# A change to a kernel

A Trainium2 kernel in raw Bass. Each change is traced through the code before it is run; then its result is given, and at the end why.

## The inputs

From the reference program:

~~~python
D_MODEL = 2048
BATCH = 1
SEQ = 256
DEPTH = 1
D_MIX = D_MODEL
D_LRU = D_MIX // 2
D_RWKV = D_MIX - D_LRU
LRU_HEADS = 8
LRU_HEAD_DIM = D_LRU // LRU_HEADS
CONV_WIDTH = 4
LRU_C = 8.0
RWKV_HEAD_DIM = 64
RWKV_HEADS = D_RWKV // RWKV_HEAD_DIM
DECAY_LORA = 64
AAA_LORA = 64
GATE_LORA = 160
RWKV_COLS = 3 * D_RWKV + DECAY_LORA + AAA_LORA + GATE_LORA
IN_COLS = 2 * D_LRU + RWKV_COLS
PEER_HEADS = 8
PEER_NKEYS = 128
PEER_EXPERTS = PEER_NKEYS * PEER_NKEYS
PEER_DQ = 256
PEER_DHALF = PEER_DQ // 2
PEER_TOPK = 16
PEER_BLOCK = 128
NORM_EPS = 1e-6
GN_EPS = 64e-5
kernel_name = "hybrid_rglru_rwkv7_peer"
~~~

The reference program's inputs, by name, type and shape:

~~~text
x: float32 [1, 256, 2048]
norm1_g: float32 [1, 2048]
w_in: float32 [1, 2048, 5408]
conv_w: float32 [1, 4, 1024]
conv_b: float32 [1, 1024]
lru_wa: float32 [1, 8, 128, 128]
lru_ba: float32 [1, 1024]
lru_wi: float32 [1, 8, 128, 128]
lru_bi: float32 [1, 1024]
lru_lambda: float32 [1, 1024]
rwkv_mu: float32 [1, 3360]
rwkv_w0: float32 [1, 1024]
rwkv_w2: float32 [1, 64, 1024]
rwkv_a0: float32 [1, 1024]
rwkv_a2: float32 [1, 64, 1024]
rwkv_g2: float32 [1, 160, 1024]
rwkv_k_k: float32 [1, 1024]
rwkv_k_a: float32 [1, 1024]
rwkv_r_k: float32 [1, 16, 64]
rwkv_lnx_w: float32 [1, 1024]
rwkv_lnx_b: float32 [1, 1024]
w_out: float32 [1, 2048, 2048]
norm2_g: float32 [1, 2048]
peer_wq: float32 [1, 2048, 2048]
peer_keys: float32 [1, 8, 2, 128, 128]
peer_u: float32 [1, 16384, 2048]
peer_v: float32 [1, 16384, 2048]
normf_g: float32 [2048]
~~~

## The kernel

This version passes the check below. Parts that the changes do not touch are left out, as marked.

~~~python
from contextlib import ExitStack
import numpy as np
import concourse.bass as bass
from concourse import mybir
F32 = mybir.dt.float32
F32R = mybir.dt.float32r
U32 = mybir.dt.uint32
BF16 = mybir.dt.bfloat16
ALU = mybir.AluOpType
ACT = mybir.ActivationFunctionType
AX_X = mybir.AxisListType.X
P = 128
SEQ = 256
NT2 = SEQ // P
D = 2048
KC = D // P
PIECE = 1024
# ... lines 18 to 22 left out
NKEY = 128
HEADS = 8
TOPK = 16
NR = 5
# ... lines 27 to 30 left out
COLS = {}
# ... lines 32 to 46 left out
ORDER = w_in_order()
N_IN = len(ORDER)
N_OUT = KC
# ... lines 50 to 71 stand in the diff
RWKV_JOBS = ["zw", "za", "gate", "ss", "kb", "bsum", "vt", "bt", "kt",
             "m1_0", "m2_0", "m1_2", "m2_2", "m3_0", "m1_1", "m2_1", "m1_3", "m2_3", "m3_1"]
for _lv in range(1, 6):
# ... lines 75 to 108 left out
    for name, i, bank in names:
# ... lines 110 to 112 left out
PLAN = psum_plan()
def full_counts():
    counts, out = [0] * 8, {}
    for (name, i), (bank, _) in PLAN.items():
# ... lines 117 to 121 left out
def hybrid_layer_kernel(nc, a, out):
    ctx = ExitStack()
    with ctx:
        sems = {}
        def sem(name):
            if name not in sems:
                sems[name] = ctx.enter_context(nc.semaphore(name))
            return sems[name]
        base = [16512]
        def at(name, shape, dt, offset):
            return nc.alloc_sbuf_tensor_at(name, shape, dt, offset=offset)
        def place(name, shape, dt=F32):
# ... lines 134 to 138 left out
        raw = [place(f"raw{i}", [P, PIECE]) for i in range(NR)]
        lo = [at(f"lo{i}", [P, PIECE], F32R, raw_at + 4 * PIECE * i) for i in range(NR)]
        hi = [place(f"hi{i}", [P, PIECE], F32R) for i in range(NR)]
        hT_at = base[0]
        hT_hi = place("hT_hi", [P, KC, SEQ], F32R)
        hT_lo = place("hT_lo", [P, KC, SEQ], F32R)
        cols_at = base[0]
        cols = place("cols", [P, NCOL])
        ident = place("ident", [P, P])
        iota = place("iota", [P, P])
        scal = place("scal", [P, 64])
        idx_at = base[0]
        idxT = place("idxT", [P, 3, SEQ])
        xpad = at("xpad", [P, SEQ + 3], F32, idx_at + 1024)
        diag = [at(f"diag{i}", [P, P], F32, idx_at + o) for i, o in enumerate((448, 2080))]
        mshift_at = base[0]
        mshift = [place(f"mshift{i}", [P, 1 + SEQ]) for i in range(2)]
        ARENA = (base[0] + 31) // 32 * 32
        ARENA_F = 32768
        end = ARENA + 4 * ARENA_F
        identb = at("identb", [P, P], BF16, end)
        assert end + 256 <= nc.sbuf_usable_end, (end, nc.sbuf_usable_end)
# ... lines 161 to 167 stand in the diff
            f[0] += int(np.prod(shape[1:]))
            return t
        masks = nx("masks", [P, N_MASK, P])
# ... lines 171 to 226 left out
        TK = TOPK_TILE * SEQ
        qT = [ar(f"qT{i}", TK + i * SEQ, [P, SEQ]) for i in range(2)]
        tk_s = ar("tk_s", TK + 512, [P, P])
# ... lines 230 to 235 left out
        sif = ar("sif", TK + 1280, [P, NT2, 2, HEADS, TOPK])
        abf = ar("abf", TK + 1792, [P, NT2, 2, HEADS, TOPK])
        best = ar("best", TK + 2304, [P, NT2, HEADS, TOPK])
        sel = ar("sel", TK + 2560, [P, NT2, 3, HEADS * TOPK])
# ... lines 240 to 263 stand in the diff
        hi_done, lo_done, mm_done = sem("hi_done"), sem("lo_done"), sem("mm_done")
        block = ctx.enter_context(nc.Block())
        def col(name, i=0, n=1):
            first = COLS[name][0] + i
            return cols[:, first:first + n]
        def colr(name):
            return col(name, 0, COLS[name][1])
# ... lines 271 to 276 stand in the diff
            return ps[:, PLAN[name, i][0]]
        def freed(name, i):
            return free[PLAN[name, i][0]]
        def wait_full(eng, name, i):
            b, n = PLAN[name, i]
            if name == "tile":
                eng.wait_ge(mm_done, 2 * i + 2)
            else:
                eng.wait_ge(full[b], FULLS[name, i])
        def wait_free(eng, name, i):
            b, n = PLAN[name, i]
            if n:
                eng.wait_ge(free[b], n)
        def wait_read(eng, name, i):
            b, n = PLAN[name, i]
            eng.wait_ge(free[b], n + 1)
        def wait_raw(eng, n, it=0, step=2 * NR):
            eng.wait_ge(raw_in[n % NR], it * (16 * step // NR) + 16 * (n // NR + 1))
        def wait_slot(eng, n, it=0, step=2 * NR):
            eng.wait_ge(mm_done, it * step + (n - NR + 1))
        def dest(t):
            kind, c = ORDER[t]
# ... lines 299 to 302 left out
        def _(sync):
# ... lines 304 to 306 left out
            def load(n, src):
                if n >= NR:
                    sync.wait_ge(mm_done, n - NR + 1)
                sync.dma_start(raw[n % NR][:, :], src).then_inc(raw_in[n % NR], 16)
            for n in range(2 * N_IN):
                load(n, a["w_in"][n // 2, n % 2])
            for c in range(N_OUT):
                ch = (c + CT) % KC
                for half in range(2):
                    load(2 * (T_OUT + c) + half,
                         a["w_out"][ch * P:(ch + 1) * P, half * PIECE:(half + 1) * PIECE])
# ... lines 318 to 348 stand in the diff
                sync.wait_ge(sem("y_done"), q + 1)
                sync.dma_start(outv[:, q // 2, part], xr[:, q // 2, part]).then_inc(sem("out_sent"), 16)
            sync.wait_ge(sem("out_sent"), 64)
        @block.gpsimd
        def _(pool):
            pool.dma_start(ident[:, :], a["consts"][:, 0:P]).then_inc(sem("ident_in"), 16)
# ... lines 355 to 368 left out
            pool.dma_start(iota[:, :], a["consts"][:, P:2 * P]).then_inc(sem("iota_in"), 16)
            for n in range(N_POOL):
                pool.wait_ge(hi_done, n + 1)
                nc.gpsimd.tensor_tensor(lo[n % NR][:, :], raw[n % NR][:, :],
                                        hi[n % NR][:, :].bitcast(F32), ALU.subtract).then_inc(lo_done, 1)
# ... lines 374 to 377 left out
                wait_read(pool, "out", i)
            pool.dma_start(keysT[:, :, :], a["keys"]).then_inc(sem("keys_in"), 16)
# ... lines 380 to 427 stand in the diff
                ins.then_inc(sem(name), 1)
                act.wait_ge(sem(name), value)
            def hi_piece(n, it=0, step=2 * NR):
                wait_raw(act, n, it, step)
                if n >= NR:
                    wait_slot(act, n, it, step)
                nc.scalar.activation(hi[n % NR][:, :], raw[n % NR][:, :], ACT.Copy).then_inc(hi_done, 1)
            def norm_root(i):
                act.wait_ge(sem("ssq_done"), i + 1)
                nc.scalar.activation(sd, ssq, ACT.Sqrt, scale=1.0 / D, bias=eps_c).then_inc(
                    sem("sd_done"), 1)
            def squares(x, sq_out, wait_sum):
                for q, (t, j) in enumerate(SUM_ORDER):
                    wait_sum(q, t, j)
                    nc.scalar.activation(sq_out[:, q], x[:, t, j * 512:(j + 1) * 512], ACT.Square,
                                         accum_out=ssq8[:, 4 * t + j:4 * t + j + 1]).then_inc(
# ... lines 444 to 454 left out
            nc.scalar.activation(x_sq[:, 1], x_sb[:, 1], ACT.Square,
                                 accum_out=ssq[:, 1:2]).then_inc(sem("square1_done"), 1)
# ... lines 457 to 482 left out
            def tile(t):
                hi_piece(2 * t + 2)
                hi_piece(2 * t + 3)
                if t:
                    result(t - 1)
# ... lines 488 to 581 left out
            for c in range(CT):
                ins = nc.scalar.activation(lt[:, c], lr[:, c], ACT.Tanh, scale=psp[:, c:c + 1],
                                           bias=psp[:, c:c + 1])
# ... lines 585 to 590 left out
            nc.scalar.activation(yL_hi[:, :, :], lt[:, :, :], ACT.Copy).then_inc(sem("yL_hi"), 1)
# ... lines 592 to 596 left out
            def scores_out(t):
                wait_full(act, "sub", t)
                nc.scalar.activation(sub[:, :, t, :], bank("sub", t)[:, 0:2 * P].rearrange(
                    "p (a b) -> p a b", a=2), ACT.Copy).then_inc(freed("sub", t), 1)
            for t in range(N_Q):
# ... lines 602 to 606 left out
                nc.scalar.activation(qT[t % 2][:, :], bank("tile", T_Q + t)[:, 0:SEQ], ACT.Copy).then_inc(
                    freed("tile", T_Q + t), 1)
# ... lines 609 to 667 stand in the diff
        @block.vector
        def _(dve):
            chain = [0]
            V = nc.vector
            def link(ins):
                chain[0] += 1
                ins.then_inc(sem("dve_chain"), 1)
                dve.wait_ge(sem("dve_chain"), chain[0])
            def mark(ins, name, value):
                ins.then_inc(sem(name), 1)
                dve.wait_ge(sem(name), value)
            def out_of(ins, name, i):
                ins.then_inc(freed(name, i), 1)
                wait_read(dve, name, i)
            def lo_piece(n, it=0, step=2 * NR):
                dve.wait_ge(hi_done, it * step + (n + 1))
                V.tensor_tensor(lo[n % NR][:, :], raw[n % NR][:, :], hi[n % NR][:, :].bitcast(F32),
                                ALU.subtract).then_inc(lo_done, 1)
            def ts(o, i, s1, s2, op0, op1=None):
                return V.tensor_scalar(o, i, s1, s2, op0, op1) if op1 is not None else \
                    V.tensor_scalar(o, i, s1, None, op0)
            def stt(o, i0, s, i1, op0, op1):
                return V.scalar_tensor_tensor(out=o, in0=i0, scalar=s, in1=i1, op0=op0, op1=op1)
# ... lines 691 to 758 left out
            def tile(t):
                if t:
                    result(t - 1)
# ... lines 762 to 962 left out
            steps = [step for t in range(NT2) for h in range(HEADS) for step in head_steps(h, t)]
# ... lines 964 to 970 left out
            steps = []
# ... lines 972 to 976 left out
            steps.append(lambda: dve.sem_inc(sem("best_sub"), 1))
            for t in range(NT2):
                for p in range(2):
# ... lines 980 to 986 left out
                    def keys(t=t, p=p):
                        o4 = oneh[:, :, :].rearrange("p (h k) a -> p h k a", h=HEADS)
                        link(V.tensor_tensor(
                            o4, o4, sif[:, t, p].unsqueeze(2).broadcast_to([P, HEADS, TOPK, TOPK]),
                            ALU.mult))
# ... lines 992 to 997 stand in the diff
                    link(V.tensor_reduce(sm[:, t], best[:, t], AX_X, ALU.add))
                    link(V.reciprocal(sm[:, t], sm[:, t]))
                    link(V.tensor_tensor(
                        sel[:, t, 2].rearrange("p (h k) -> p h k", h=HEADS), best[:, t],
                        sm[:, t].unsqueeze(2).broadcast_to([P, HEADS, TOPK]), ALU.mult))
                dve.sem_inc(sem("sel_done"), 1)
            dve.wait_ge(sem("iota_in"), 16)
            last = 2 * (T_U + U_FIRST) + 2
            while steps:
                lo_piece(piece)
                if piece % 2:
                    steps.pop(0)()
                piece += 1
            assert U_EXP <= piece // 2 - T_U + 2 and piece + 4 <= last, (piece // 2 - T_U, last)
            for n in range(piece, last):
# ... lines 1013 to 1109 stand in the diff
            link(V.reciprocal(rs, sd))
            for q in range(4):
                part = slice((q % 2) * PIECE, (q % 2 + 1) * PIECE)
# ... lines 1113 to 1115 left out
        def _(pe):
            def mm(o, lhsT, rhs, start, stop):
                return nc.tensor.matmul(o, lhsT, rhs, start=start, stop=stop, skip_group_check=True)
            def project(n, o, turning=None):
# ... lines 1120 to 1129 left out
            def tile(t, turning=None, pieces=(0, 1)):
                if 0 in pieces:
                    wait_free(pe, "tile", t)
                for n in (2 * t + q for q in pieces):
                    pe.wait_ge(lo_done, n + 1)
                    project(n, bank("tile", t)[:, 0:SEQ], turning)
            def rows_out(n, act_hi, act_lo, banks, start, stop):
                for t in range(NT2):
                    ah, al = (x[:, t * P:(t + 1) * P] for x in (act_hi, act_lo))
                    for w, lhsT, s, e in ((hi[n % NR], ah, start, False), (lo[n % NR], ah, False, False),
                                          (hi[n % NR], al, False, stop)):
                        for j in range(2):
                            ins = mm(banks(t, j), lhsT, w[:, j * 512:(j + 1) * 512], s, e)
                ins.then_inc(mm_done, 1)
# ... lines 1144 to 1370 left out
            def key_scores(t):
# ... lines 1372 to 1377 left out
                ins.then_inc(full[PLAN["sub", t][0]], 1)
            for t in range(N_Q):
                tile(T_Q + t, turning=None if t else "x2")
# ... lines 1381 to 1460 stand in the diff
    same = (t // CHUNK) == (s // CHUNK)
    def pairs(lv):
# ... lines 1463 to 1469 left out
    parts = [eye, np.broadcast_to(s, (P, P))] + masks + [reset.reshape(P, -1)]
# ... lines 1471 to 1488 left out
    for t, (kind, c) in enumerate(ORDER):
        first = starts[kind] + c * P
        part = w_in[:, first:first + P]
# ... lines 1492 to 1500 left out
        "peer_u": _tiles(i["peer_u"][0].T), "peer_v": i["peer_v"][0].reshape(NKEY, NKEY, D),
# ... lines 1502 to 1518 left out
~~~

## The check

Each version is built for the chip and then run in the instruction-level simulator with its race detector on. The run must end, and the outputs must be finite and agree with the reference within bounds. A version can fail by a data race, a semaphore race, a deadlock, NaN or inf, wrong values, a read of memory that it has not written, or a refusal by the build. The simulator fills memory that was never written with NaN and refuses most reads of bytes that still belong to an earlier tile. The race detector takes semaphore waits and drains, with what follows from them, as order. Queue order serves between TensorE's matmuls and transposes, except in the row-tile case below; on another engine it does not order a compute instruction's write after an earlier compute instruction's read, whatever the distance. It also counts as data races, when nothing orders them, two engines on one PSUM bank and 32-partition quadrant, reads included; two matmuls from different row tiles of one tiling mode into one bank and quadrant; and two Pool instructions in which different Q7 cores both read or both write the same 16 partitions, the cores being counted from each operand's start partition. A wait on an engine's compute instruction covers its earlier compute instructions. Most reads of SBUF or PSUM bytes last written under another tensor's name are refused, padding included.

## Change 1, to the kernel above

~~~diff
--- before.py
+++ after.py
@@ -50,22 +50,28 @@
 N_Q = KC
 N_U = NKEY
 N_V = NKEY
+N_QUAD = NKEY // 4
 T_OUT = N_IN
 T_Q = T_OUT + N_OUT
 T_U = T_Q + N_Q
 T_V = T_U + N_U
 N_MASK = 10
 N_POOL = 2 * T_OUT + 11
-TOPK_TILE = 95
+TOPK_TILE = 96
 ROOM = [{0, 1, 2, 3, 4, 6, 7, 8, 9}] * 3 + [{2, 3, 4, 6, 7, 8, 9}]
 SUM_ORDER = [(t, 2 * half + j) for half in range(2) for t in range(NT2) for j in range(2)]
 U_EXP = 50
 U_FIRST = 65
-I_EARLY = 64
-N_LATE = NKEY - I_EARLY
-N_G2 = SEQ // 2
-N_G4 = SEQ // 4
-LATE_BANK = {-1: 5, 0: 4, 1: 5, 2: 6, 3: 7, 4: 5}
+DD = 1536
+DS = D - DD
+N_V_COLS = (PIECE, DD - PIECE)
+TOK4 = 4
+N_TOK4 = SEQ // TOK4
+S_LAG = 8
+BC_TOK = 16
+N_BC = SEQ // BC_TOK
+N_GATHER = 6
+PICKS = HEADS * TOPK
 SHIFTED = [t for t, (kind, _) in enumerate(ORDER) if kind in ("lora", "r", "k", "v")]
 MU = {t: {"r": 0, "k": CT, "v": 2 * CT, "lora": 3 * CT}[ORDER[t][0]] + ORDER[t][1] for t in SHIFTED}
 MARKS = [range(9, 18), range(18, 27), range(27, 36), range(36, N_IN)]
@@ -161,7 +167,7 @@
         def ar(name, first, shape, dt=F32):
             assert first + int(np.prod(shape[1:])) <= ARENA_F, name
             return at(name, shape, dt, ARENA + 4 * first)
-        actg = ar("actg", 0, [P, NKEY, SEQ])
+        Zq = ar("Zq", 0, [P, N_QUAD, SEQ, 4])
         f = [0]
         def nx(name, shape, dt=F32):
             t = ar(name, f[0], shape, dt)
@@ -240,24 +246,32 @@
         sm = ar("sm", TK + 3328, [P, NT2, HEADS])
         sub = ar("sub", TK + 4096, [P, NT2, 2 * HEADS, P])
         oneh = ar("oneh", TK + 4096, [P, HEADS * TOPK, TOPK])
-        assert nc.sbuf_usable_end - end >= 768
-        parts = at("parts", [P, 3, SEQ], BF16, mshift_at)
-        oneI = [at(f"oneI{i}", [P, 2, I_EARLY], BF16, mshift_at + 1536 + 256 * i) for i in range(2)]
-        oneJ = [at(f"oneJ{i}", [P, 2, P], BF16, idx_at + 2048 + 512 * i) for i in range(2)]
-        oneG = [at(f"oneG{i}", [P, 2, 3, I_EARLY], BF16, o) for i, o in enumerate((cols_at, end))]
-        rest = ar("rest", TK, [P, SEQ])
-        oneJ4 = [at(f"oneJ4_{i}", [P, 4, P], BF16, hT_at + 1024 * i) for i in range(3)]
-        oneI4 = [at(f"oneI4_{i}", [P, 4, NKEY - I_EARLY], BF16, hT_at + 3072 + 512 * i)
-                 for i in range(3)]
-        oneG4 = [at(f"oneG4_{i}", [P, 4, 3, NKEY - I_EARLY], BF16, hT_at + 4608 + 1536 * i)
-                 for i in range(3)]
-        a_hi = [at(f"a_hi{i}", [P, SEQ], F32R, hT_at + 9728 + 1024 * i) for i in range(NR)]
-        a_lo = [at(f"a_lo{i}", [P, SEQ], F32R, hT_at + 14848 + 1024 * i) for i in range(NR)]
+        jrow = ar("jrow", TK + 3584, [P, NT2, PICKS], BF16)
+        rowf = ar("rowf", TK + 3712, [P, NT2, PICKS])
+        row_ids = at("row_ids", [P, NT2, PICKS], U32, mshift_at)
+        wgt = at("wgt", [P, SEQ], F32, mshift_at + 1024)
+        oneJT = [at(f"oneJT{i}", [P, TOK4, P], F32, hT_at + 2048 * i) for i in range(3)]
+        oneJ = [at(f"oneJ{i}", [P, TOK4, P], F32, hT_at + 6144 + 2048 * i) for i in range(3)]
+        oneG = [at(f"oneG{i}", [P, TOK4, P], F32, hT_at + 12288 + 2048 * i) for i in range(3)]
+        jcast = [at(f"jcast{i}", [P, BC_TOK, P], BF16, hT_at + 18432 + 4096 * i) for i in range(2)]
+        wT = at("wT", [P, NT2, PICKS], F32, hT_at + 26624)
+        got = [at(f"got{i}", [P, DS], F32, hT_at + o)
+               for i, o in enumerate((27648, 29696, 18432, 20480, 22528, 24576))]
+        a_hi = [at(f"a_hi{i}", [P, 4, SEQ], F32R, hT_at + 4096 * i) for i in range(2)]
+        a_lo = [at(f"a_lo{i}", [P, 4, SEQ], F32R, hT_at + 8192 + 4096 * i) for i in range(2)]
         xr = ar("xr", 0, [P, NT2, D])
         gf = ar("gf", 4096, [P, D])
         xr_sq = ar("xr_sq", 6144, [P, 8, 512])
         ps = ctx.enter_context(nc.psum_tensor("ps", [P, 8, 512], F32))
+        jrow_dram = nc.dram_tensor("jrow_spill", (SEQ, PICKS), BF16, kind="Internal").ap()
         x2_dram = nc.dram_tensor("x2_spill", (P, NT2 * D), F32, kind="Internal").ap()
+        iota_ps = ps[:, 5, 0:P]
+        def pick_bank(g):
+            return ps[:, g % 2]
+        def gate_bank(g):
+            return ps[:, 2 + g % 3]
+        def sum_bank(t):
+            return ps[:, 6 + t]
         full = [sem(f"bank_full{i}") for i in range(8)]
         free = [sem(f"bank_free{i}") for i in range(8)]
         raw_in = [sem(f"raw_in{i}") for i in range(NR)]
@@ -271,6 +285,7 @@
         rs, ssq, sd = scal[:, 0:2], scal[:, 2:4], scal[:, 4:6]
         hw0, ha0, hba, hbi, nsp = (scal[:, 6 + 8 * i:14 + 8 * i] for i in range(5))
         eps_c, gneps_c, ssq8 = scal[:, 46:47], scal[:, 47:48], scal[:, 48:56]
+        minus_p, one_c = scal[:, 56:57], scal[:, 57:58]
         omu, oka, psp = idxT[:, 0, 0:27], idxT[:, 0, 32:40], idxT[:, 0, 40:48]
         sp = [idxT[:, 0, 48 + 8 * i:56 + 8 * i] for i in range(7)]
         def bank(name, i):
@@ -318,31 +333,15 @@
             for t in range(N_Q):
                 for half in range(2):
                     load(2 * (T_Q + t) + half, a["wq"][t, half])
-            def load_in_loop(n, src, it, step):
-                wait_slot(sync, n, it, step)
-                sync.dma_start(raw[n % NR][:, :], src).then_inc(raw_in[n % NR], 16)
-            def u_load(it, tiles=NR):
-                for q in range(2 * tiles):
-                    load_in_loop(2 * T_U + q, a["peer_u"][it * NR + q // 2, q % 2], it, 2 * NR)
-            def v_row(i, half):
-                return a["peer_v"][i, :, half * PIECE:(half + 1) * PIECE]
-            with sync.Fori(0, N_U // NR) as it:
-                u_load(it)
-            u_load(N_U // NR, N_U % NR)
-            for half in range(2):
-                first = 2 * T_V + half * I_EARLY
-                with sync.Fori(0, I_EARLY // NR) as it:
-                    for b in range(NR):
-                        load_in_loop(first + b, v_row(it * NR + b, half), it, NR)
-                for i in range(I_EARLY // NR * NR, I_EARLY):
-                    load(first + i, v_row(i, half))
-            first = 2 * (T_V + I_EARLY)
-            with sync.Fori(0, N_LATE // NR) as it:
-                for q in range(2 * NR):
-                    load_in_loop(first + q, v_row(it * NR + (I_EARLY + q // 2), q % 2), it, 2 * NR)
-            for i in range(N_LATE // NR * NR, N_LATE):
+            for t in range(N_U):
                 for half in range(2):
-                    load(first + 2 * i + half, v_row(I_EARLY + i, half))
+                    load(2 * (T_U + t) + half, a["peer_u"][t, half])
+            for i in range(N_V):
+                for half, first in enumerate((0, PIECE)):
+                    n, w = 2 * (T_V + i) + half, N_V_COLS[half]
+                    sync.wait_ge(mm_done, n - NR + 1)
+                    sync.dma_start(raw[n % NR][:, 0:w], a["peer_v"][i, :, first:first + w]).then_inc(
+                        raw_in[n % NR], 16)
             outv = out.rearrange("o (t p) d -> p (o t) d", p=P)
             for q in range(4):
                 part = slice((q % 2) * PIECE, (q % 2 + 1) * PIECE)
@@ -380,48 +379,62 @@
             pool.dma_start(x2_dram, x2[:, :, :].rearrange("p t d -> p (t d)")).then_inc(
                 sem("x2_out"), 16)
             pool.wait_ge(sem("x2_out"), 16)
-            def scaled(made, used, tok, count, one_i, one_g):
-                pool.wait_ge(sem("onehots_made"), made)
-                if used is not None:
-                    pool.wait_ge(sem("gates_made"), used)
-                shape = [P, count, 3, I_EARLY]
-                nc.gpsimd.tensor_tensor(
-                    one_g[:, :, :, :], one_i[:, :, :].unsqueeze(2).broadcast_to(shape),
-                    parts[:, :, bass.ds(tok, count)].rearrange("p k t -> p t k").unsqueeze(
-                        3).broadcast_to(shape), ALU.mult).then_inc(sem("gates_scaled"), 1)
-            def early_scaled(it, r):
-                early = isinstance(it, int) and it * (2 * NR) + (r - 2 * U_FIRST) < 2
-                scaled(it * (2 * NR) + (r - 2 * U_FIRST + 1),
-                       None if early else it * (2 * NR) + (r - 2 * U_FIRST - 1),
-                       it * (4 * NR) + (2 * r - 4 * U_FIRST), 2, oneI[r % 2], oneG[r % 2])
-            def late_scaled(it, b):
-                early = isinstance(it, int) and it * NR + b < 2
-                scaled(it * NR + (N_G2 + b + 1), None if early else it * NR + (N_G2 + b - 1),
-                       it * (4 * NR) + 4 * b, 4, oneI4[b % 3], oneG4[b % 3])
-            for r in range(2 * NR):
-                early_scaled(U_FIRST // NR, r)
-            with pool.Fori(U_FIRST // NR + 1, N_U // NR) as it:
-                for r in range(2 * NR):
-                    early_scaled(it, r)
-            for r in range(2 * (N_U % NR) + 2):
-                early_scaled(N_U // NR, r)
-            for b in range(NR):
-                late_scaled(0, b)
-            with pool.Fori(1, I_EARLY // NR) as it:
-                for b in range(NR):
-                    late_scaled(it, b)
-            for b in range(I_EARLY % NR):
-                late_scaled(I_EARLY // NR, b)
+            for t in range(NT2):
+                pool.wait_ge(sem("jrow_made"), t + 1)
+                pool.dma_start(jrow_dram[t * P:(t + 1) * P], jrow[:, t]).then_inc(sem("jrow_out"), 16)
+            def cast_rows(c):
+                if c < 2:
+                    pool.wait_ge(mm_done, 2 * T_V)
+                else:
+                    pool.wait_ge(sem("oneJT_made"), TOK4 * (c - 1))
+                pool.dma_start(jcast[c % 2][:, :, :].rearrange("p t e -> p (t e)"),
+                               jrow_dram[c * BC_TOK:(c + 1) * BC_TOK].rearrange(
+                                   "t e -> (t e)").partition_broadcast(P)).then_inc(
+                    sem(f"jcast_in{c % 2}"), 16)
+            def one_hot_j(g):
+                if g >= 3:
+                    pool.wait_ge(sem("gates_made"), g - 2)
+                for k in range(TOK4):
+                    tok = TOK4 * g + k
+                    ins = nc.gpsimd.tensor_scalar(oneJ[g % 3][:, k], iota[:, :], idxT[:, 1, tok:tok + 1],
+                                                  None, ALU.is_equal)
+                ins.then_inc(sem("oneJ_made"), 1)
+            v_rows = a["peer_v"].rearrange("i j (q d) -> (i j q) d", d=DS)
+            def gather(k):
+                t, e = k // PICKS, k % PICKS
+                if k >= N_GATHER:
+                    pool.wait_ge(sem("picks_used"), k - N_GATHER + 1)
+                pool.indirect_dma_start(
+                    out=got[k % N_GATHER][:, :], out_offset=None, in_=v_rows,
+                    in_offset=bass.IndirectOffsetOnAxis(ap=row_ids[:, t, e:e + 1], axis=0)).then_inc(
+                    sem(f"got_in{k % N_GATHER}"), 16)
+            pool.wait_ge(sem("jrow_out"), 32)
+            for i in range(3):
+                wait_read(pool, "idx", i)
+            pool.wait_ge(sem("rows_made"), 1)
+            for c in range(3):
+                cast_rows(c)
+            gather(0)
+            gather(1)
+            for g in range(N_TOK4):
+                if g >= 2 and (g + 10) % 4 == 0 and (g + 10) // 4 < N_BC:
+                    cast_rows((g + 10) // 4)
+                one_hot_j(g)
+            pool.wait_ge(sem("oneJT_made"), N_TOK4)
             xr_flat = xr[:, :, :].rearrange("p t d -> p (t d)")
-            for q in range(8):
-                pool.wait_ge(sem("alo_done"), 2 * I_EARLY + 2 + 4 * q)
-                pool.dma_start(xr_flat[:, q * 512:(q + 1) * 512],
-                               x2_dram[:, q * 512:(q + 1) * 512]).then_inc(sem("xr_in"), 16)
-            for q in range(4):
-                pool.wait_ge(sem("alo_done"), 2 * I_EARLY + 34 + 4 * q)
-                pool.dma_start(gf[:, q * 512:(q + 1) * 512],
-                               a["normf_g"][q * 512:(q + 1) * 512].partition_broadcast(P)).then_inc(
-                    sem("gf_in"), 16)
+            for k in range(2, NT2 * PICKS):
+                gather(k)
+                if k >= 128 and k % 8 == 0 and k < 192:
+                    q = (k - 128) // 8
+                    pool.wait_ge(sem("alo_done"), q // 2 + 1)
+                    pool.dma_start(xr_flat[:, q * 512:(q + 1) * 512],
+                                   x2_dram[:, q * 512:(q + 1) * 512]).then_inc(sem("xr_in"), 16)
+                if k >= 192 and k % 8 == 0 and k < 224:
+                    q = (k - 192) // 8
+                    pool.wait_ge(sem("alo_done"), 6)
+                    pool.dma_start(gf[:, q * 512:(q + 1) * 512],
+                                   a["normf_g"][q * 512:(q + 1) * 512].partition_broadcast(P)).then_inc(
+                        sem("gf_in"), 16)
         @block.scalar
         def _(act):
             def mark(ins, name, value):
@@ -609,59 +622,84 @@
             scores_out(N_Q - 2)
             scores_out(N_Q - 1)
             act.wait_ge(sem("x2_out"), 16)
-            def u_gelu(it, b):
-                act.wait_ge(mm_done, it * (2 * NR) + 2 * (T_U + b + 1))
+            def scores_in(i):
+                wait_full(act, "tile", T_U + i)
+                nc.scalar.activation(Zq[:, i // 4, :, i % 4], bank("tile", T_U + i)[:, 0:SEQ],
+                                     ACT.Copy).then_inc(freed("tile", T_U + i), 1)
+            for i in range(N_U):
+                if i < N_U - 1:
+                    hi_piece(2 * (T_U + i) + 2)
+                    hi_piece(2 * (T_U + i) + 3)
+                if i == TOPK_TILE:
+                    act.wait_ge(sem("jrow_out"), 32)
+                    act.wait_ge(sem("rows_made"), 1)
+                if i:
+                    scores_in(i - 1)
+                if i == U_EXP:
+                    act.wait_ge(sem("best_sub"), 1)
+                    nc.scalar.activation(best[:, :, :, :], best[:, :, :, :], ACT.Exp).then_inc(
+                        sem("best_exp"), 1)
+                if i == U_FIRST:
+                    for q in range(3):
+                        wait_full(act, "idx", q)
+                        nc.scalar.activation(idxT[:, q], bank("idx", q)[:, 0:SEQ], ACT.Copy).then_inc(
+                            freed("idx", q), 1)
+            scores_in(N_U - 1)
+            def v_hi(n):
+                w = N_V_COLS[n % 2]
+                wait_raw(act, n)
+                wait_slot(act, n)
+                nc.scalar.activation(hi[n % NR][:, 0:w], raw[n % NR][:, 0:w], ACT.Copy).then_inc(hi_done, 1)
+            def one_hot_jt(g):
+                c = g // 4
+                act.wait_ge(sem(f"jcast_in{c % 2}"), 16 * (c // 2 + 1))
+                if g >= 3:
+                    act.wait_ge(sem("picks_out"), g - 2)
+                tok = slice(TOK4 * (g % 4), TOK4 * (g % 4) + TOK4)
+                nc.scalar.activation(oneJT[g % 3][:, :, :], jcast[c % 2][:, tok], ACT.Abs,
+                                     bias=minus_p).then_inc(sem("far_made"), 1)
+                act.wait_ge(sem("far_made"), g + 1)
+                nc.scalar.activation(oneJT[g % 3][:, :, :], oneJT[g % 3][:, :, :], ACT.Relu, scale=-1.0,
+                                     bias=one_c).then_inc(sem("oneJT_made"), 1)
+            def gates_in(g):
+                act.wait_ge(sem("gates_made"), g + 1)
                 nc.scalar.activation(
-                    actg[:, bass.ds(it * NR + b, 1), :].rearrange("p a b -> p (a b)"),
-                    ps[:, b % NR, 0:SEQ], ACT.Gelu_apprx_tanh).then_inc(free[b % NR], 1)
-            def u_body(it, first=False, tiles=NR):
-                for b in range(tiles):
-                    hi_piece(2 * (T_U + b) + 2, it)
-                    hi_piece(2 * (T_U + b) + 3, it)
-                    if not (first and b == 0):
-                        u_gelu(it, b - 1)
-            u_body(0, True)
-            with act.Fori(1, U_EXP // NR) as it:
-                u_body(it)
-            act.wait_ge(sem("best_sub"), 1)
-            nc.scalar.activation(best[:, :, :, :], best[:, :, :, :], ACT.Exp).then_inc(
-                sem("best_exp"), 1)
-            with act.Fori(U_EXP // NR, U_FIRST // NR) as it:
-                u_body(it)
-            for i in range(3):
-                wait_full(act, "idx", i)
-                nc.scalar.activation(idxT[:, i], bank("idx", i)[:, 0:SEQ], ACT.Copy).then_inc(
-                    freed("idx", i), 1)
-            with act.Fori(U_FIRST // NR, N_U // NR) as it:
-                u_body(it)
-            u_body(N_U // NR, tiles=N_U % NR)
-            u_gelu(N_U // NR, N_U % NR - 1)
-            def act_hi(k, i, it=0):
-                nc.scalar.activation(a_hi[k % NR][:, :], actg[:, bass.ds(it * NR + i, 1), :].rearrange(
-                    "p a b -> p (a b)"), ACT.Copy).then_inc(sem("ahi_done"), 1)
-            act.wait_ge(sem("gates_used"), N_G2)
-            act_hi(0, 0)
-            for half in range(2):
-                first, k = 2 * T_V + half * I_EARLY, half * I_EARLY
-                with act.Fori(0, I_EARLY // NR) as it:
-                    for b in range(NR):
-                        hi_piece(first + b + 2, it, NR)
-                        act_hi(k + b + 1, b + 1, it)
-                for i in range(I_EARLY // NR * NR, I_EARLY):
-                    hi_piece(first + i + 2)
-                    if half == 1 and i == I_EARLY - 1:
-                        act.wait_ge(sem("gates_used"), N_G2 + N_G4)
-                    act_hi(k + i + 1, 0 if half == 0 and i == I_EARLY - 1 else i + 1)
-            first, k = 2 * (T_V + I_EARLY), 2 * I_EARLY
-            with act.Fori(0, N_LATE // NR) as it:
-                for b in range(NR):
-                    hi_piece(first + 2 * b + 2, it)
-                    hi_piece(first + 2 * b + 3, it)
-                    act_hi(k + b + 1, I_EARLY + b + 1, it)
-            for i in range(N_LATE // NR * NR, N_LATE - 1):
-                hi_piece(first + 2 * i + 2)
-                hi_piece(first + 2 * i + 3)
-                act_hi(k + i + 1, I_EARLY + i + 1)
+                    Zq[:, :, TOK4 * g:TOK4 * g + TOK4, :].rearrange("p q t k -> p t q k"),
+                    gate_bank(g).rearrange("p (t q k) -> p t q k", t=TOK4, k=4), ACT.Copy).then_inc(
+                    sem("gates_placed"), 1)
+            def weights_turned(t):
+                act.wait_ge(sem("wT_out"), t + 1)
+                nc.scalar.activation(wT[:, t], sum_bank(t)[:, 0:P], ACT.Copy).then_inc(
+                    sem("wT_in"), 1)
+            for s in range(N_TOK4 + S_LAG + 1):
+                if s < N_TOK4:
+                    one_hot_jt(s)
+                if s % 4 == 1 and 5 <= s <= N_TOK4 + 1:
+                    b = (s - 5) // 4
+                    act.wait_ge(sem("picks_summed"), 4 * b + 4)
+                    nc.scalar.activation(wgt[:, 16 * b:16 * b + 16], wgt[:, 16 * b:16 * b + 16],
+                                         ACT.Gelu_apprx_tanh).then_inc(sem("gelu_done"), 1)
+                if s > S_LAG:
+                    gates_in(s - S_LAG - 1)
+                if s == 44:
+                    weights_turned(0)
+                if 30 <= s < 30 + NR:
+                    v_hi(2 * T_V + s - 30)
+            weights_turned(1)
+            def act_hi(q):
+                if q >= 2:
+                    act.wait_ge(mm_done, 2 * T_V + 8 * (q - 1))
+                nc.scalar.activation(a_hi[q % 2][:, :, :], Zq[:, q].rearrange("p t k -> p k t"),
+                                     ACT.Copy).then_inc(sem("ahi_done"), 1)
+            act.wait_ge(sem("gates_made"), N_TOK4)
+            act.wait_ge(sem("gates_placed"), N_TOK4)
+            act_hi(0)
+            act_hi(1)
+            for n in range(2 * T_V + NR, 2 * (T_V + N_V)):
+                v_hi(n)
+                done = n - 2 * T_V - NR
+                if done % 8 == 7 and done // 8 + 2 < N_QUAD:
+                    act_hi(done // 8 + 2)
             nc.scalar.activation(scal[:, 63:64], eps_c, ACT.Sqrt)
             squares(xr, xr_sq, lambda q, t, j: act.wait_ge(sem("xr_done"), q + 1))
             norm_root(2)
@@ -992,6 +1030,14 @@
                     def total(t=t, p=p):
                         link(V.tensor_reduce(sel[:, t, p], oneh[:, :, :], AX_X, ALU.add))
                     steps += [one_hot, keys, total]
+                def row_numbers(t=t):
+                    V.tensor_copy(jrow[:, t], sel[:, t, 1]).then_inc(sem("jrow_made"), 1)
+                    link(ts(rowf[:, t], sel[:, t, 0], float(NKEY * (D // DS)), float(D // DS - 1),
+                            ALU.mult, ALU.add))
+                    link(stt(rowf[:, t], sel[:, t, 1], float(D // DS), rowf[:, t], ALU.mult, ALU.add))
+                    if t:
+                        V.tensor_copy(row_ids[:, :, :], rowf[:, :, :]).then_inc(sem("rows_made"), 1)
+                steps.append(row_numbers)
             def softmax():
                 dve.wait_ge(sem("best_exp"), 1)
                 for t in range(NT2):
@@ -1013,97 +1059,81 @@
                 if n == last - 4:
                     softmax()
                 lo_piece(n)
-            def onehots(tok, count, one_j, one_i, first_i):
-                for which, dst, keys in ((1, one_j, iota[:, :]), (0, one_i, iota[:, first_i:first_i + 64])):
-                    ins = V.tensor_tensor(
-                        dst[:, :, :],
-                        idxT[:, which, bass.ds(tok, count)].unsqueeze(2).broadcast_to(dst.shape),
-                        keys.unsqueeze(1).broadcast_to(dst.shape), ALU.is_equal)
-                ins.then_inc(sem("onehots_made"), 1)
-            def gated(m, tok, count, b, first_i):
-                dve.wait_ge(sem("gates_made"), m + 1)
-                v = actg[:, first_i:first_i + 64, bass.ds(tok, count)].rearrange("p i t -> p t i")
-                V.tensor_tensor(v, v, ps[:, b, 0:64 * count].rearrange("p (t i) -> p t i", t=count),
-                                ALU.mult).then_inc(sem("gates_used"), 1)
+            V.memset(one_c, 1.0)
+            link(V.tensor_tensor_reduce(out=tk_s[:, :], in0=ident[:, :], in1=iota[:, :], scale=-1.0,
+                                        scalar=0.0, op0=ALU.mult, op1=ALU.add, accum_out=minus_p))
+            wait_read(dve, "idx", 0)
+            V.tensor_copy(iota_ps, iota[:, :]).then_inc(sem("iota_ps_made"), 1)
+            for n in range(last, 2 * T_V):
+                lo_piece(n)
             for i in range(3):
                 wait_read(dve, "idx", i)
-            link(V.tensor_copy(parts[:, 0], idxT[:, 2]))
-            link(V.tensor_tensor(rest[:, :], idxT[:, 2], parts[:, 0], ALU.subtract))
-            link(V.tensor_copy(parts[:, 1], rest[:, :]))
-            link(V.tensor_tensor(parts[:, 2], rest[:, :], parts[:, 1], ALU.subtract))
-            wait_read(dve, "tile", T_U + I_EARLY - 1)
-            def early_onehots(it, r):
-                m = it * (2 * NR) + (r - 2 * U_FIRST)
-                if not (isinstance(it, int) and m < 2):
-                    dve.wait_ge(sem("gates_made"), it * (2 * NR) + (r - 2 * U_FIRST - 1))
-                onehots(it * (4 * NR) + (2 * r - 4 * U_FIRST), 2, oneJ[r % 2], oneI[r % 2], 0)
-            def early_gated(it, r):
-                gated(it * (2 * NR) + (r - 2 * U_FIRST), it * (4 * NR) + (2 * r - 4 * U_FIRST), 2,
-                      5 + r % 2, 0)
-            def u_body(it, first=False, tiles=NR):
-                for r in range(2 * tiles):
-                    early_onehots(it, r)
-                    lo_piece(2 * T_U + r + 2, it)
-                    if not (first and r == 0):
-                        early_gated(it, r - 1)
-            u_body(U_FIRST // NR, True)
-            with dve.Fori(U_FIRST // NR + 1, N_U // NR) as it:
-                u_body(it)
-            u_body(N_U // NR, tiles=N_U % NR)
-            for r in range(2 * (N_U % NR), 2 * (N_U % NR) + 2):
-                early_onehots(N_U // NR, r)
-                early_gated(N_U // NR, r - 1)
-            early_gated(N_U // NR, r)
-            for t in range(T_V - NR, T_V):
-                wait_read(dve, "tile", t)
-            dve.wait_ge(sem("gates_used"), N_G2)
-            def act_lo(k, i, it=0):
-                dve.wait_ge(sem("ahi_done"), it * NR + (k + 1))
-                V.tensor_tensor(a_lo[k % NR][:, :], actg[:, bass.ds(it * NR + i, 1), :].rearrange(
-                    "p a b -> p (a b)"), a_hi[k % NR][:, :].bitcast(F32), ALU.subtract).then_inc(
+            dve.wait_ge(sem("iota_ps_made"), 1)
+            def v_lo(n):
+                w = N_V_COLS[n % 2]
+                dve.wait_ge(hi_done, n + 1)
+                V.tensor_tensor(lo[n % NR][:, 0:w], raw[n % NR][:, 0:w],
+                                hi[n % NR][:, 0:w].bitcast(F32), ALU.subtract).then_inc(lo_done, 1)
+            def scaled(g):
+                if g >= 3:
+                    dve.wait_ge(sem("gates_made"), g - 2)
+                for k in range(TOK4):
+                    tok = TOK4 * g + k
+                    ins = ts(oneG[g % 3][:, k], iota_ps, idxT[:, 0, tok:tok + 1], wgt[:, tok:tok + 1],
+                             ALU.is_equal, ALU.mult)
+                ins.then_inc(sem("oneG_made"), 1)
+            def summed(g):
+                dve.wait_ge(sem("picks_out"), g + 1)
+                for k in range(TOK4):
+                    tok = TOK4 * g + k
+                    pb = pick_bank(g)[:, k * P:(k + 1) * P]
+                    ins = V.scalar_tensor_tensor(out=pb, in0=iota[:, :], scalar=idxT[:, 0, tok:tok + 1],
+                                                 in1=pb, op0=ALU.is_equal, op1=ALU.mult,
+                                                 accum_out=wgt[:, tok:tok + 1])
+                ins.then_inc(sem("picks_summed"), 1)
+            for s in range(1, N_TOK4 + S_LAG):
+                if s % 4 == 2 and 6 <= s <= N_TOK4 + 2:
+                    b = (s - 6) // 4
+                    dve.wait_ge(sem("gelu_done"), b + 1)
+                    part = slice(16 * b, 16 * b + 16)
+                    mark(V.tensor_tensor(wgt[:, part], wgt[:, part], idxT[:, 2, part], ALU.mult),
+                         "w_done", b + 1)
+                if s >= S_LAG - 1 and s - S_LAG + 1 < N_TOK4:
+                    scaled(s - S_LAG + 1)
+                if s - 1 < N_TOK4:
+                    summed(s - 1)
+                if 34 <= s < 34 + NR:
+                    v_lo(2 * T_V + s - 34)
+            def act_lo(q):
+                dve.wait_ge(sem("ahi_done"), q + 1)
+                V.tensor_tensor(a_lo[q % 2][:, :, :], Zq[:, q].rearrange("p t k -> p k t"),
+                                a_hi[q % 2][:, :, :].bitcast(F32), ALU.subtract).then_inc(
                     sem("alo_done"), 1)
-            def late_onehots(it, b):
-                if not (isinstance(it, int) and it * NR + b < 2):
-                    dve.wait_ge(sem("gates_made"), it * NR + (N_G2 + b - 1))
-                onehots(it * (4 * NR) + 4 * b, 4, oneJ4[b % 3], oneI4[b % 3], I_EARLY)
-            def late_gated(it, b):
-                gated(it * NR + (N_G2 + b), it * (4 * NR) + 4 * b, 4, LATE_BANK[b], I_EARLY)
-            def early_v(it, b, half, prev=True, next_i=None):
-                if half == 0:
-                    late_onehots(it, b)
-                lo_piece(2 * T_V + half * I_EARLY + b + 2, it, NR)
-                if half == 0 and prev:
-                    late_gated(it, b - 1)
-                act_lo(half * I_EARLY + b + 1, b + 1 if next_i is None else next_i, it)
-            act_lo(0, 0)
-            for half in range(2):
-                for b in range(NR):
-                    early_v(0, b, half, prev=b > 0)
-                with dve.Fori(1, I_EARLY // NR) as it:
-                    for b in range(NR):
-                        early_v(it, b, half)
-                for b in range(I_EARLY % NR):
-                    at_end = half == 0 and b == I_EARLY % NR - 1
-                    early_v(I_EARLY // NR, b, half,
-                            next_i=-(I_EARLY // NR) * NR if at_end else None)
-                if half == 0:
-                    late_gated(I_EARLY // NR, I_EARLY % NR - 1)
-            first, k = 2 * (T_V + I_EARLY), 2 * I_EARLY
-            with dve.Fori(0, N_LATE // NR) as it:
-                for b in range(NR):
-                    lo_piece(first + 2 * b + 2, it)
-                    lo_piece(first + 2 * b + 3, it)
-                    act_lo(k + b + 1, I_EARLY + b + 1, it)
-            for i in range(N_LATE // NR * NR, N_LATE - 1):
-                lo_piece(first + 2 * i + 2)
-                lo_piece(first + 2 * i + 3)
-                act_lo(k + i + 1, I_EARLY + i + 1)
+            def picked(k):
+                t, e = k // PICKS, k % PICKS
+                dve.wait_ge(sem(f"got_in{k % N_GATHER}"), 16 * (k // N_GATHER + 1))
+                mark(stt(sum_bank(t), got[k % N_GATHER][:, :], wT[:, t, e:e + 1], sum_bank(t), ALU.mult,
+                         ALU.add), "picks_used", k + 1)
+            act_lo(0)
+            act_lo(1)
+            dve.wait_ge(sem("wT_in"), 2)
+            for t in range(NT2):
+                V.memset(sum_bank(t), 0.0).then_inc(sem("sums_zero"), 1)
+            dve.wait_ge(sem("sums_zero"), 2)
+            for n in range(2 * T_V + NR, 2 * (T_V + N_V)):
+                v_lo(n)
+                done = n - 2 * T_V - NR
+                if done % 8 == 7 and done // 8 + 2 < N_QUAD:
+                    act_lo(done // 8 + 2)
+                picked(done)
+            for k in range(2 * N_V - NR, NT2 * PICKS):
+                picked(k)
             dve.wait_ge(sem("xr_in"), 16 * 8)
             dve.wait_ge(sem("gf_in"), 16 * 4)
             for q, (t, j) in enumerate(SUM_ORDER):
                 dve.wait_ge(mm_done, 2 * (T_V + N_V) - 1 + q // 4)
                 xs = xr[:, t, j * 512:(j + 1) * 512]
-                V.tensor_tensor(xs, xs, bank("peer", 4 * (j // 2) + 2 * t + j % 2), ALU.add).then_inc(
+                V.tensor_tensor(xs, xs, sum_bank(t) if j == 3 else ps[:, 3 * t + j], ALU.add).then_inc(
                     sem("xr_done"), 1)
             sum_squares(2)
             dve.wait_ge(sem("sd_done"), 3)
@@ -1381,80 +1411,64 @@
                 if t:
                     key_scores(t - 1)
             key_scores(N_Q - 1)
-            def u_body(it, tiles=NR, gates=False, first=False):
-                for b in range(tiles):
-                    pe.wait_ge(free[b], it + PLAN["tile", T_U + b][1])
-                    for half in range(2):
-                        n = 2 * (T_U + b) + half
-                        pe.wait_ge(lo_done, it * (2 * NR) + (n + 1))
-                        project(n, ps[:, b, 0:SEQ])
-                        if gates:
-                            early_gates(it, 2 * b + half)
-            def gate_products(m_made, m_used, one_j, one_g, b):
-                pe.wait_ge(sem("gates_scaled"), m_made)
-                if m_used is not None:
-                    pe.wait_ge(sem("gates_used"), m_used)
-                count = one_j.shape[1]
-                for k in range(count):
+            for i in range(N_U):
+                if i == U_FIRST:
+                    pe.wait_ge(sem("sel_done"), 1)
                     for q in range(3):
-                        ins = mm(ps[:, b, 64 * k:64 * k + 64], one_j[:, k], one_g[:, k, q],
-                                 k == 0 and q == 0, k == count - 1 and q == 2)
+                        wait_free(pe, "idx", q)
+                        for t in range(NT2):
+                            ins = nc.tensor.transpose(bank("idx", q)[:, t * P:(t + 1) * P], sel[:, t, q],
+                                                      ident[:, :])
+                        ins.then_inc(full[PLAN["idx", q][0]], 1)
+                tile(T_U + i)
+            def picks(g):
+                pe.wait_ge(sem("oneJT_made"), g + 1)
+                if g >= 2:
+                    pe.wait_ge(sem("picks_summed"), g - 1)
+                for k in range(TOK4):
+                    ins = mm(pick_bank(g)[:, k * P:(k + 1) * P], oneJT[g % 3][:, k],
+                             Zq[:, :, TOK4 * g + k, :], k == 0, k == TOK4 - 1)
+                ins.then_inc(sem("picks_out"), 1)
+            def gates(g):
+                pe.wait_ge(sem("oneJ_made"), g + 1)
+                pe.wait_ge(sem("oneG_made"), g + 1)
+                if g >= 3:
+                    pe.wait_ge(sem("gates_placed"), g - 2)
+                for k in range(TOK4):
+                    ins = mm(gate_bank(g)[:, k * P:(k + 1) * P], oneJ[g % 3][:, k], oneG[g % 3][:, k],
+                             k == 0, k == TOK4 - 1)
                 ins.then_inc(sem("gates_made"), 1)
-            def early_gates(it, r):
-                m = it * (2 * NR) + (r - 2 * U_FIRST)
-                early = isinstance(it, int) and m < 2
-                gate_products(it * (2 * NR) + (r - 2 * U_FIRST + 1),
-                              None if early else it * (2 * NR) + (r - 2 * U_FIRST - 1),
-                              oneJ[r % 2], oneG[r % 2], 5 + r % 2)
-            def late_gates(it, b):
-                early = isinstance(it, int) and it * NR + b < 2
-                gate_products(it * NR + (N_G2 + b + 1), None if early else it * NR + (N_G2 + b - 1),
-                              oneJ4[b % 3], oneG4[b % 3], LATE_BANK[b])
-            with pe.Fori(0, U_FIRST // NR) as it:
-                u_body(it)
-            pe.wait_ge(sem("sel_done"), 1)
-            for i in range(3):
-                wait_free(pe, "idx", i)
-                for t in range(NT2):
-                    ins = nc.tensor.transpose(bank("idx", i)[:, t * P:(t + 1) * P], sel[:, t, i],
-                                              ident[:, :])
-                ins.then_inc(full[PLAN["idx", i][0]], 1)
-            for i in range(3):
-                wait_read(pe, "idx", i)
-            u_body(U_FIRST // NR, gates=True)
-            with pe.Fori(U_FIRST // NR + 1, N_U // NR) as it:
-                u_body(it, gates=True)
-            u_body(N_U // NR, N_U % NR, gates=True)
-            for r in range(2 * (N_U % NR), 2 * (N_U % NR) + 2):
-                early_gates(N_U // NR, r)
-            for b in range(8):
-                wait_free(pe, "peer", b)
-            def v_piece(n, k, half, it=0, step=2 * NR, start=False, stop=False):
-                pe.wait_ge(sem("alo_done"), it * NR + (k + 1))
-                pe.wait_ge(lo_done, it * step + (n + 1))
-                rows_out(n, a_hi[k % NR], a_lo[k % NR], lambda t, j: ps[:, 4 * half + 2 * t + j],
-                         start, stop)
-            def early_v(it, b, half, start=False):
-                v_piece(2 * T_V + half * I_EARLY + b, half * I_EARLY + b, half, it, NR, start)
-                if half == 0:
-                    late_gates(it, b)
-            for half in range(2):
-                for b in range(NR):
-                    early_v(0, b, half, start=b == 0)
-                with pe.Fori(1, I_EARLY // NR) as it:
-                    for b in range(NR):
-                        early_v(it, b, half)
-                for b in range(I_EARLY % NR):
-                    early_v(I_EARLY // NR, b, half)
-                if half == 0:
-                    pe.wait_ge(sem("gates_used"), N_G2 + N_G4)
-            first, k = 2 * (T_V + I_EARLY), 2 * I_EARLY
-            with pe.Fori(0, N_LATE // NR) as it:
-                for q in range(2 * NR):
-                    v_piece(first + q, k + q // 2, q % 2, it)
-            for i in range(N_LATE // NR * NR, N_LATE):
+            def weights_out(t):
+                pe.wait_ge(sem("w_done"), 8 * t + 8)
+                nc.tensor.transpose(sum_bank(t)[:, 0:P], wgt[:, t * P:(t + 1) * P],
+                                    ident[:, :]).then_inc(sem("wT_out"), 1)
+            for i in range(N_U - NR, N_U):
+                wait_read(pe, "tile", T_U + i)
+            for s in range(N_TOK4 + S_LAG):
+                if s < N_TOK4:
+                    picks(s)
+                if s >= S_LAG:
+                    gates(s - S_LAG)
+                if s == 40:
+                    weights_out(0)
+            weights_out(1)
+            pe.wait_ge(sem("wT_in"), 2)
+            pe.wait_ge(sem("gates_placed"), N_TOK4)
+            pe.wait_ge(sem("picks_summed"), N_TOK4)
+            for i in range(N_V):
+                pe.wait_ge(sem("alo_done"), i // 4 + 1)
                 for half in range(2):
-                    v_piece(first + 2 * i + half, k + i, half, stop=i == N_LATE - 1)
+                    n = 2 * (T_V + i) + half
+                    pe.wait_ge(lo_done, n + 1)
+                    for t in range(NT2):
+                        ah, al = (x[(i // 4) % 2][:, i % 4, t * P:(t + 1) * P] for x in (a_hi, a_lo))
+                        for w, lhsT, s, e in ((hi[n % NR], ah, i == 0, False),
+                                              (lo[n % NR], ah, False, False),
+                                              (hi[n % NR], al, False, i == N_V - 1)):
+                            for j in range(N_V_COLS[half] // 512):
+                                ins = mm(ps[:, 3 * t + 2 * half + j], lhsT, w[:, j * 512:(j + 1) * 512],
+                                         s, e)
+                    ins.then_inc(mm_done, 1)
 def _consts():
     t, s = np.arange(P)[:, None], np.arange(P)[None, :]
     eye = np.eye(P)
~~~

### Trace

1. Inventory, in diff order.
- Constants: `TOPK_TILE` 95 to 96, `DD = 1536`, `DS = 512`, `TOK4`, `S_LAG`, `N_GATHER`.
- SBUF: `Zq` replaces `actg`. New `jrow`, `rowf`, `row_ids`, `wgt`, and overlays on hT: `oneJT`, `oneJ`, `oneG`, `jcast`, `wT`, `got`, `a_hi`, `a_lo`.
- PSUM: picks in banks 0-1, gates in 2-4, `iota_ps` in 5, sums in 6-7. DRAM: `jrow_dram`.
- sync: unrolled U loads, V loads of 1024 and 512 columns.
- Pool: row spill, broadcasts, one-hots, gathers, xr and gf loads.
- ACT: raw scores, `oneJT`, gelu of picked values, placement, `wT`, V split.
- DVE: row numbers, `minus_p`, `iota_ps`, sums, `oneG`, gathered accumulation.
- PE: picks, gates, two transposes, V over six banks.

2. Arena. `Zq` takes 32·256·4 = 32768 floats, exactly `ARENA_F`. Tile i writes inside quad i//4, so tile 96 is the first to touch float 24576, which is TK. Inside TK, `sel` is 2560..3328, `sm` ends at 3344, `jrow` has 3584..3712, `rowf` 3712..3968 and `sub` starts at 4096. Does ACT overwrite live data? At i=96 ACT waits `jrow_out` 32 and `rows_made` 1, before `scores_in(96)` at i=97. `sel` was turned by PE before ACT read idx at i=65. The late write to `tk_s` is linked on DVE and precedes lo pieces that tile 96 needs.

3. hT overlay, 32768 bytes. `oneJT` 0..6144, `oneJ` to 12288, `oneG` to 18432, `jcast` to 26624, `wT` to 27648, `got[0:2]` to 31744. The first writers are `cast_rows(0)` and what follows it; Pool waits `mm_done` 2*T_V, so all U matmuls have read hT. ACT's `oneJT` follows through `jcast_in0`, and DVE's `oneG` through `picks_out`. `got[2:6]` lie on `jcast`; gather(2) comes after `oneJT_made` 64. `a_hi` 0..8192 and `a_lo` 8192..16384 cover the one-hots only after `gates_made` 64.

4. Row numbers. `v_rows` splits D into 4 pieces. `rowf` = 512·i + 3, then + 4·j: the last 512 columns of expert (i,j), at most 65535, exact in fp32. `row_ids` and `wgt` use 2048 of the 2112 `mshift` bytes. The indirect read takes `row_ids[:, t, e:e+1]` with tokens on partitions, matching `sel`. Pool waits `rows_made`.

5. Do the two extra steps break the build assert? It needs `piece // 2 - T_U` to be at least 48 and `piece + 4 <= last`, a window from 48 to 64. The starting piece and `head_steps` are left out, so this cannot be decided from print. With the assert held, `best_sub` falls at least 28 pieces before the end, at or below 2T_U+100, while ACT has issued hi pieces through 2T_U+103 before it waits at i=50. No cycle there.

6. Picks arithmetic. `minus_p` = -sum(ident·iota) = -p. Abs(j_e-p), then Relu(1-x), gives the one-hot of j on partition j, column e. Times `Zq[:, :, tok, :]` this gives Z[j_e, i] per pick. `summed` masks by i and sums along the row into `wgt[e, tok]`. The Trainium skill does not say how `accum_out` reduces on this three-operand form; this is a residual risk. Only in1 is in PSUM, so the one-PSUM-input rule holds. Bank 0 or 1 is rewritten by picks(g) only after `picks_summed` g-1, which is summed(g-2).

7. First_mm in shared banks. k=0 starts and clears the bank's bits, and k=1..3 write disjoint columns with clear bits, thus overwriting. All four are closed single products, so clearing costs nothing. In the V phase each of banks 3t+2half+j gets one start at i=0, then accumulates.

8. Pipeline at a middle step, s=33. ACT jt(33) waits `picks_out` 31. Gelu for b=7 waits `picks_summed` 32, produced at DVE step 32. DVE step 34 waits `gelu_done` 8 and marks `w_done` 8. Scaled(28), at step 35, reads tokens 112..115, in batch 7, already multiplied. It waits `gates_made` 26, from PE step 33. Gates(25) needs oneG(25) from DVE step 32 and `gates_placed` 23, gates(22), placed by ACT at step 31. All points lie earlier, so there is no cycle. First trip: scaled(0) is at s=7, after the product at s=6. Last: b=15 at ACT s=65 waits 64, and summed(63) is at DVE s=64.

9. Pool in that pipeline. `cast_rows(3)` at g=2 waits `oneJT_made` 8; jt(7) needs picks(4), and no gate is needed before ACT step 9. At g=6, c=4 waits 12; ACT before jt(11) needs gates(1), whose oneJ exists. In general it waits g+6, for which ACT needs at most gates(g-5). The last cast is c=15 at g=50. The buffer parity is protected by 4(c-1), the users of c-2.

10. Placement. Gates(g) computes sum over e of oneJ[e,j]·oneG[e,i], hence [j,i], and ACT writes it over the tokens of group g. picks(g) read those tokens eight PE steps earlier, and `gates_made` covers it. Zq is reread by `act_hi` only after `gates_placed` 64.

11. Bank 5. `iota_ps` is written after `wait_read(dve, "idx", 0)`. The plan is left out; whether idx 0 is bank 5 is not printed. PE's first V write to bank 5 needs `alo_done` 1, after every `scaled`. Bank 6: the transpose is at PE s=40 with `w_done` 8, ACT reads it, and DVE clears after `wT_in` 2. PE does not return to banks 6-7. `iota` itself is ordered for Pool through `jrow_made`, since DVE waited `iota_in`.

12. V phase. V pieces 0..4 are split during s=30..38 with slots at most 2T_V. `act_hi(2)` waits 2T_V+8, the end of quad 0, and ACT's preceding v_hi(2T_V+12) needed the same number. act_lo(q) precedes the PE piece 8q. `picked(k)` waits its slot's semaphore at 16(k//6+1), and gather k waits picked(k-6). Pool's alo waits reach 4 at k=176 and 6 for gf; DVE makes those at done 15 and 31, needing no such late gather.

13. Tail. The xr piece q overlays quad q//2 and waits that quad's `alo_done`; gf is quads 4-5 and waits 6. The final add reads 3t+j or the sum bank for j=3. At q<4 only j=0,1 are read, while PE may still write 3t+2: separate banks.

14. Operands. Pool touches no PSUM, DMA touches none, writes to PSUM are fp32, and pointer scalars are fp32. The 3-D moving operand `Zq[:, :, tok, :]` has 128 elements, within limits.

15. Weighing. No printed line yields a race, stale read, cycle or wrong index. The residual risks are the unseen step count in the assert, the bank plan, and the `accum_out` form. The riskiest new access is the gather into `got[2:6]` over `jcast`, closed by `pool.wait_ge(sem("oneJT_made"), N_TOK4)`. The forecast is a pass.

Verdict before the run: it passes the check (chance of passing: 75 in 100).

### Result

The version passed the check. It also gave the right result on a Trainium2 chip.

## Why change 1 passed

A near version failed with a data race:

~~~text
PsumBankConflict: PSUM bank conflict (core 0): PE WRITE(ps) and the earlier DVE READ(ps) both use PSUM bank 5, partitions 0-31, and nothing orders them: the earlier instruction is DVE instruction #1442 and engine PE is only synchronized with DVE instructions through #1430.
[cut]
~~~

From that version to this one:

~~~diff
--- before.py
+++ after.py
@@ -670,5 +670,5 @@
             def weights_turned(t):
                 act.wait_ge(sem("wT_out"), t + 1)
-                nc.scalar.activation(wT[:, t], ps[:, 5, (t + 1) * P:(t + 2) * P], ACT.Copy).then_inc(
+                nc.scalar.activation(wT[:, t], sum_bank(t)[:, 0:P], ACT.Copy).then_inc(
                     sem("wT_in"), 1)
             for s in range(N_TOK4 + S_LAG + 1):
@@ -1117,7 +1117,7 @@
             act_lo(0)
             act_lo(1)
+            dve.wait_ge(sem("wT_in"), 2)
             for t in range(NT2):
                 V.memset(sum_bank(t), 0.0).then_inc(sem("sums_zero"), 1)
-            dve.wait_ge(sem("wT_in"), 2)
             dve.wait_ge(sem("sums_zero"), 2)
             for n in range(2 * T_V + NR, 2 * (T_V + N_V)):
@@ -1441,6 +1441,5 @@
             def weights_out(t):
                 pe.wait_ge(sem("w_done"), 8 * t + 8)
-                pe.wait_ge(sem("iota_ps_made"), 1)
-                nc.tensor.transpose(ps[:, 5, (t + 1) * P:(t + 2) * P], wgt[:, t * P:(t + 1) * P],
+                nc.tensor.transpose(sum_bank(t)[:, 0:P], wgt[:, t * P:(t + 1) * P],
                                     ident[:, :]).then_inc(sem("wT_out"), 1)
             for i in range(N_U - NR, N_U):
~~~

It could most easily break where PE turns `wgt` while DVE is still in its loop. At `if s == 40`, `weights_out(0)` waits only `w_done` 8, which DVE marks at its step 34. DVE then goes on reading bank 5: each `scaled(g)` takes `iota_ps`, four reads per group, up to `scaled(63)`. The transpose now writes `sum_bank(t)[:, 0:P]`, bank 6 or 7, so it never shares a bank with those reads.

The near version wrote `ps[:, 5, (t + 1) * P:(t + 2) * P]`. Its columns were disjoint from `iota_ps`, and it waited `iota_ps_made`, but that orders only the copy into the bank. The message shows the result: PE write against DVE read #1442 on bank 5, with PE synchronized only through #1430. That read is likely one of the `scaled` reads. The rule, in the message and in the skill's PSUM page, is per bank and 32-partition quadrant, reads included, whatever the columns.

The move creates a new need: ACT reads the sum banks, and DVE clears them. `dve.wait_ge(sem("wT_in"), 2)` now stands before the `V.memset`. PE's first V write to bank 5 waits `alo_done` 1, which follows every `scaled`.

The trace in hindsight. The forecast was right. Step 11 comes nearest to the hazard: it traced bank 5 to `alo_done` 1 and the clear of the sum banks to `wT_in` 2. It did not set the transposes against the running `iota_ps` reads, the hazard that the near version met. Recounted and holding: the window 48 to 64 in step 5, the lags in step 8 (`scaled(28)` waits 26), the cast waits g+6 in step 9, and 65535 in step 4. Step 5 rested on the left-out starting piece and `head_steps`, step 11 on the left-out bank plan, and step 6 on how `accum_out` reduces. The pass settles all three for the checker; the right result on the chip supports the `accum_out` reading there.

To carry over. When a PSUM region is put to new use, list every engine that still reads any column of that bank, and require a wait that covers the last such read, not just the write that filled it. When a result moves to another bank, check that the wait on its reader stands before the next clear of that bank.
